# A change to a kernel

A Trainium2 kernel in raw Bass. Each change is traced through the code before it is run; then its result is given, and at the end why.

## The inputs

From the reference program:

~~~python
D_MODEL = 1024
BATCH = 1
SEQ = 256
DEPTH = 4
GRID_W = 64
CTX_LEN = 256
N_MIXERS = 3
N_RWKV = (DEPTH + 2) // 3
N_SSD = (DEPTH + 1) // 3
N_ATTN = DEPTH // 3
NORM_EPS = 1e-6
RW_HEAD = 64
RW_HEADS = D_MODEL // RW_HEAD
RW_DECAY_LORA = 64
RW_A_LORA = 64
RW_GATE_LORA = 128
RW_GN_EPS = 64e-5
SSD_INNER = 2 * D_MODEL
SSD_HEAD = 64
SSD_HEADS = SSD_INNER // SSD_HEAD
SSD_GROUPS = 8
SSD_STATE = 128
SSD_CONV = 3
SSD_CHUNK = 64
SSD_CONV_DIM = SSD_INNER + 2 * SSD_GROUPS * SSD_STATE
SSD_IN_DIM = SSD_INNER + SSD_CONV_DIM + 2 * SSD_HEADS
AT_HEADS = 16
AT_KV_HEADS = 4
AT_HEAD = 64
AT_WINDOW = 128
AT_BLOCK = 128
ROPE_BASE = 10000.0
FFN_DIM = 2816
FFN_CONV = 3
kernel_name = 'hybrid_rwkv_ssd_swa_flow_backbone'
~~~

The reference program's inputs, by name, type and shape:

~~~text
x: float32 [1, 256, 1024]
c: float32 [1, 1024]
ctx: float32 [1, 256, 1024]
c_ctx: float32 [1024]
ada_w: float32 [4, 1024, 6144]
ada_b: float32 [4, 6144]
norm1_g: float32 [4, 1024]
norm2_g: float32 [4, 1024]
ffn_w_in: float32 [4, 1024, 5632]
ffn_conv: float32 [4, 3, 5632]
ffn_w_out: float32 [4, 2816, 1024]
final_g: float32 [1024]
rw_mu: float32 [2, 6, 1024]
rw_wr: float32 [2, 1024, 1024]
rw_wk: float32 [2, 1024, 1024]
rw_wv: float32 [2, 1024, 1024]
rw_wo: float32 [2, 1024, 1024]
rw_w0: float32 [2, 2, 1024]
rw_w1: float32 [2, 2, 1024, 64]
rw_w2: float32 [2, 2, 64, 1024]
rw_a0: float32 [2, 2, 1024]
rw_a1: float32 [2, 2, 1024, 64]
rw_a2: float32 [2, 2, 64, 1024]
rw_g1: float32 [2, 1024, 128]
rw_g2: float32 [2, 128, 1024]
rw_kk: float32 [2, 1024]
rw_ka: float32 [2, 1024]
rw_rk: float32 [2, 16, 64]
rw_ln_g: float32 [2, 1024]
rw_ln_b: float32 [2, 1024]
ssd_w_in: float32 [1, 1024, 6208]
ssd_conv_w: float32 [1, 3, 4096]
ssd_conv_b: float32 [1, 4096]
ssd_dt_bias: float32 [1, 2, 32]
ssd_a_log: float32 [1, 2, 32]
ssd_d: float32 [1, 32]
ssd_norm_g: float32 [1, 2048]
ssd_w_out: float32 [1, 2048, 1024]
at_w_qkv: float32 [1, 1024, 1536]
at_w_o: float32 [1, 1024, 1024]
at_sink: float32 [1, 16]
~~~

## The kernel

This version passes the check below. Parts that the changes do not touch are left out, as marked.

~~~python
from contextlib import ExitStack, contextmanager
import concourse.bass as bass
from concourse import mybir
P = 128
D = 1024
KD = D // P
CTX = 256
SEQ = 256
T = CTX + SEQ
SEG = 256
NCH = T // P
DEPTH = 4
F = 2816
# ... lines 14 to 20 stand in the diff
LOG_W = 0.6065306597126334
MID = 38.8
HEADS = 16
SSD_IN = 6208
INNER = 2048
NEG = -1.0e30
ORDER = [[0, 1, 2, 3], [1, 0, 3, 2]]
# ... lines 28 to 31 left out
CONST = ["ident", "mean", "blk", "cent", "blkmean", "ones", "mask8", "lev8", "lev16", "lev32", "lev64",
# ... lines 33 to 35 left out
class Counts:
# ... lines 37 to 39 left out
    def mark(self, sem, label, n=1):
        name = getname(sem)
        self.now[name] = self.now.get(name, 0) + n
        assert label is None or label not in self.marks, label
        if label is not None:
            self.marks[label] = (name, self.now[name], self.loop_name)
        return n
    def at(self, label, i=None, back=0):
        if self.draft is None:
            return 1
        name, value, loop = self.draft.marks[label]
        if loop is None:
            return value
        step, trips = self.draft.loops[loop][name]
        if i is None:
            return value + (trips - 1) * step
        value -= back * step
        assert value >= 1, (label, value)
        return i * step + value
    def here(self, sem, i=None):
        name = getname(sem)
        value = self.now.get(name, 0)
# ... lines 62 to 65 left out
        step, _ = self.draft.loops[self.loop_name][name]
        return i * step + value
    def end(self, sem, stage):
        self.ends[(getname(sem), stage)] = self.now.get(getname(sem), 0)
    def ended(self, sem, stage):
        return 1 if self.draft is None else self.draft.ends.get((getname(sem), stage), 0)
    @contextmanager
    def loop(self, eng, name, trips):
        before = dict(self.now)
# ... lines 75 to 78 left out
        for sem, v in list(self.now.items()):
            step = v - before.get(sem, 0)
            if step:
                self.loops.setdefault(name, {})[sem] = (step, trips)
                self.now[sem] = before.get(sem, 0) + trips * step
def getname(sem):
    return sem if isinstance(sem, str) else sem.name
def program(nc, a, out, draft, scratch, layers=range(DEPTH), mixers=True, only=range(DEPTH)):
    C = Counts(draft)
    ctx = ExitStack()
    with ctx:
# ... lines 90 to 93 left out
        PS = ctx.enter_context(nc.psum_tensor("PS", [P, 8, 512], F32))
# ... lines 95 to 99 left out
        WORK = sb("WORK", WORK_N)
# ... lines 101 to 104 left out
        MC = sb("MC", 5)
        SC = sb("SC", KD, 2)
        SEGS = (slice(0, SEG), slice(SEG, T))
        def const(name, n=1):
            c = CONST.index(name)
            return K[:, c * P:(c + n) * P]
        pe_done = sem("pe_done")
        w_used = sem("w_used")
        act_done = sem("act_done")
        vec_done = sem("vec_done")
# ... lines 115 to 128 left out
        w2_used = sem("w2_used")
        PROGRESS = (pe_done, w_used, act_done, vec_done, pool_done)
        pe, act, vec, pool, sp = nc.tensor, nc.scalar, nc.vector, nc.gpsimd, nc.sync
        def enter(eng, own, stage):
            for s in PROGRESS:
                if s not in own and C.ended(s, stage) > 0:
                    eng.wait_ge(s, C.ended(s, stage))
        def leave(own, stage):
            for s in own:
                C.end(s, stage)
        def v(ins, label=None, i=None):
            ins.then_inc(vec_done, C.mark(vec_done, label))
            vec.wait_ge(vec_done, C.here(vec_done, i))
        def s(ins, label=None, i=None):
            ins.then_inc(act_done, C.mark(act_done, label))
            act.wait_ge(act_done, C.here(act_done, i))
        def g(ins, label=None, i=None):
            ins.then_inc(pool_done, C.mark(pool_done, label))
            pool.wait_ge(pool_done, C.here(pool_done, i))
        def load_unit(i, label, *parts):
            slot = C.now.get("unit", 0) % 2
            sp.wait_ge(w_used, C.here("unit", i) + 1)
            sp.sem_inc(loads_started, 1)
            C.mark("unit", None)
            for n, (dst, src) in enumerate(parts):
                last = n == len(parts) - 1
                sp.dma_start(dst(WR[:, slot]), src).then_inc(
                    w_loaded[slot], C.mark(w_loaded[slot], label if last else None, 16))
        def rows(w):
            return w.rearrange("(k p) n -> p k n", p=P)
        def unit(w, k0, nk, c0, nc_=P):
            return (lambda slot: slot[:, 0:nk, 0:nc_], w[:, k0:k0 + nk, bass.ds(c0, nc_)])
        def use_unit(i, label, outs, rhs, nk, first, last, m=P):
            slot = C.now.get("w_unit_pe", 0) % 2
            C.mark("w_unit_pe", None)
            pe.wait_ge(w_loaded[slot], C.at(label, i))
            for k in range(nk):
                mm = pe.matmul(outs, WR[:, slot, k, 0:m], rhs(k), start=first and k == 0, stop=last and k == nk - 1)
            mm.then_inc(w_used, C.mark(w_used, label + ".used"))
# ... lines 168 to 188 left out
        def columns(b, c0, n):
            return PV[:, bass.ds(c0 + first_column[b], n)]
        def start_sp():
            sp.dma_start(K[:, :], a["consts"]).then_inc(vec_loaded, C.mark(vec_loaded, "consts", 16))
            for b, parts in enumerate(blocks):
                r = 0
                for n, part in enumerate(parts):
                    sp.dma_start(ST[r:r + part.shape[0], b, :], part).then_inc(
                        vec_loaded, C.mark(vec_loaded, "params" if (b, n) == (16, len(parts) - 1) else None, 16))
                    r += part.shape[0]
            sp.dma_start(XIN[:, 0:2, :], a["ctx"][0].rearrange("(c p) d -> p c d", p=P)).then_inc(
                in_loaded, C.mark(in_loaded, None, 16))
            sp.dma_start(XIN[:, 2:4, :], a["x"][0].rearrange("(c p) d -> p c d", p=P)).then_inc(
# ... lines 202 to 229 left out
        def start_vec():
            vec.memset(MC[:, :], 0.0).then_inc(vec_done, C.mark(vec_done, None, LEAD))
# ... lines 232 to 245 left out
        def ada_sp():
            enter(sp, (), "start")
            w = rows(a["ada_w"][0])
            with C.loop(sp, "ada", 2) as i:
                for q in range(3):
                    sp.wait_ge(*((pe_done, C.at("ada.2", i, 1)) if q == 2 else (vec_done, C.at(f"ada.acc{q}", i, 1))))
                    sp.sem_inc(loads_started, 1)
                    sp.dma_start(ADA[:, q], w[:, :, bass.ds(i * 1536 + q * 512, 512)]).then_inc(
# ... lines 254 to 283 left out
        def mod_rows(l, tile, n, ps, label, i):
            bias = columns(3 * l, tile, n).unsqueeze(2).broadcast_to([P, n, 2])
# ... lines 286 to 304 left out
        def ride_pool(tag, l, i, n, tile):
            pool.wait_ge(vec_done, C.at(f"{tag}.acc", i, 1))
            pool.sem_inc(loads_started, 1)
            pool.dma_start(AW[:, 0:KD * n * P].rearrange("p (k c) -> p k c", k=KD),
                           rows(a["ada_w"][l])[:, :, bass.ds(tile * P, n * P)]).then_inc(
# ... lines 310 to 418 left out
        def taps(dst, src, w0, w2, lo, label=None, i=None):
# ... lines 420 to 497 left out
        def end_sp():
            for c in range(2):
                sp.wait_ge(act_done, C.at(f"o{c}1"))
                sp.dma_start(out[0, c * P:(c + 1) * P, :], OUT[:, c, :]).then_inc(stored, C.mark(stored, None, 16))
            sp.wait_ge(stored, C.here(stored))
# ... lines 503 to 677 left out
        CP = WORK[:, 10368:10384].rearrange("p (k m) -> p k m", k=4)
# ... lines 679 to 708 left out
        def ssd_pe(l, lo):
# ... lines 710 to 718 left out
            with C.loop(pe, "ssd", 8) as i:
# ... lines 720 to 729 left out
                for c in range(NCH):
                    cs = slice(c * P, (c + 1) * P)
# ... lines 732 to 736 left out
                for c in range(NCH):
                    for d in range(2):
                        ch = ORDER[d][c]
                        cs = slice(ch * P, (ch + 1) * P)
                        if c < NCH - 1:
                            if c:
                                pe.wait_ge(vec_done, C.at(f"ssd.st{c - 1}{d}", i))
# ... lines 744 to 761 left out
        def ssd_act(l, lo):
# ... lines 763 to 770 left out
            with C.loop(act, "ssd", 8) as i:
                act.wait_ge(vec_done, C.at("ssd.cp", i))
                act.wait_ge(pe_done, C.at("ssd.ms", i, 1))
                for q in range(4):
                    act.wait_ge(w_used, C.at(f"ssd.w{q}.used", i))
                    s(act.activation(XS[:, q, :], PS[:, q, :], ACT.Identity, scale=CP[:, 1, q:q + 1],
                                     bias=CP[:, 3, q:q + 1]), f"ssd.c{q}", i)
# ... lines 778 to 783 left out
                for q in range(2):
                    act.wait_ge(pe_done, C.at(f"ssd.xt{q}", i))
                    s(act.activation(XT[:, :, q * P:(q + 1) * P], PS[:, 6 + q, :].rearrange("p (c f) -> p c f", c=NCH),
                                     ACT.Copy), f"ssd.xtok{q}", i)
                act.wait_ge(pe_done, C.at("ssd.xt2", i))
                s(act.activation(BT[:, :, :], PS[:, 0, :].rearrange("p (c f) -> p c f", c=NCH), ACT.Copy), "ssd.bt", i)
# ... lines 790 to 799 left out
                s(act.activation(SQG[:, :, :], YT_[:, :, :], ACT.Square), "ssd.sq", i)
                act.wait_ge(pe_done, C.at("ssd.ms", i))
                s(act.activation(RSG, PS[:, 6, :], ACT.Ln, bias=MC[:, 0:1]), None, i)
                s(act.activation(RSG, RSG, ACT.Exp, scale=-0.5), "ssd.rs", i)
            leave((act_done,), f"mix{l}")
        def ssd_vec(l, lo):
            enter(vec, (vec_done,), f"n1{l}")
            Z, E, R, S, S2, Q, DT, AC_ = DTw
            vec.wait_ge(side_loaded[1], C.at("ssd.params"))
            for h in range(2):
                ph = slice(64 * h, 64 * h + 64)
                v(vec.tensor_copy(DCOL[ph, :], DALL[ph, :].rearrange("p (m h) -> p h m", h=2)[:, h, :]))
            vec.wait_ge(w_used, C.at("ssd.wdt.used"))
            v(vec.tensor_scalar(Z, PS[0:64, 0, :], DTB, None, ALU.add), "ssd.z")
            vec.wait_ge(act_done, C.at("ssd.e"))
            v(vec.tensor_scalar(R, E, 2.0, None, ALU.add))
            v(vec.reciprocal(R, R))
            v(vec.tensor_tensor(S, E, R, ALU.mult))
            v(vec.tensor_tensor(S2, S, S, ALU.mult))
            v(vec.tensor_scalar(Q, S2, 1.0 / 15, None, ALU.mult))
            for n in (13, 11, 9, 7, 5, 3):
                v(vec.scalar_tensor_tensor(Q, Q, 1.0 / n, S2, ALU.add, ALU.mult))
            v(vec.scalar_tensor_tensor(Q, Q, 1.0, S, ALU.add, ALU.mult))
            v(vec.tensor_scalar(Z, Z, 0.0, None, ALU.max))
            v(vec.scalar_tensor_tensor(DT, Q, 2.0, Z, ALU.mult, ALU.add))
            vec.wait_ge(act_done, C.at("ssd.a"))
            v(vec.tensor_scalar(ALOG, ALOG, -1.0, None, ALU.mult))
            v(vec.tensor_scalar(S, DT, ALOG, None, ALU.mult))
            for c in range(NCH):
                cs = slice(c * P, (c + 1) * P)
                v(vec.tensor_tensor_scan(AC_[:, cs], const("ones")[0:64, :], S[:, cs], 0.0, ALU.mult, ALU.add))
            b3 = lambda ap: ap[32:64, :].rearrange("p (c t) -> p c t", c=NCH)
            v(vec.tensor_tensor(b3(Q), b3(AC_)[:, :, P - 1:P].broadcast_to([32, NCH, P]), b3(AC_), ALU.subtract))
            v(vec.tensor_tensor(b3(AC_), b3(Q), b3(S), ALU.add), "ssd.acs")
# ... lines 834 to 838 left out
            with C.loop(vec, "ssd", 8) as i:
                v(vec.tensor_copy(CP[:, :, 0:2], cw[:, :, bass.ds(i * 2, 2)]), None, i)
                v(vec.tensor_copy(CP[:, :, 2], cw[:, :, i + 16]), None, i)
                v(vec.tensor_copy(CP[:, :, 3], cw[:, :, i + 24]), None, i)
                for d in range(2):
                    v(vec.tensor_copy(ACG[:, :, d, :], ACST[:, :, bass.ds(i * 4 + 32 * d, 4)]), None, i)
                    v(vec.tensor_copy(DTG[:, :, d, :], DTT[:, :, bass.ds(i * 4 + 32 * d, 4)]), None, i)
                v(vec.tensor_copy(DG, DCOL[:, bass.ds(i * 2, 2)]), None, i)
# ... lines 847 to 851 left out
                for d in range(2):
                    ends = ACB[:, 4 * d:4 * d + 4, :].rearrange("p e (c t) -> p c e t", c=NCH)[:, :, :, END[d]]
                    v(vec.tensor_tensor(TE[:, d, :, :], ends, ACG[:, :, d, :], ALU.subtract),
# ... lines 855 to 858 left out
                for d in range(2):
                    v(vec.tensor_tensor(XDT[:, d, :, :].rearrange("p c (e f) -> p c e f", e=4), xt4,
                                        DTG[:, :, d, :].unsqueeze(3).broadcast_to([P, NCH, 4, 64]), ALU.mult), None, i)
                vec.wait_ge(act_done, C.at("ssd.te", i))
                for d in range(2):
                    v(vec.tensor_tensor(XTE[:, d, :, :].rearrange("p c (e f) -> p c e f", e=4),
                                        XDT[:, d, :, :].rearrange("p c (e f) -> p c e f", e=4),
                                        TE[:, d, :, :].unsqueeze(3).broadcast_to([P, NCH, 4, 64]), ALU.mult), None, i)
                vec.wait_ge(pe_done, C.at("ssd.cb", i))
                for d in range(2):
                    v(vec.tensor_tensor(CBM[:, d, :, :], PS[:, 1, :].rearrange("p (c t) -> p c t", c=NCH),
                                        const(f"gi{d}").unsqueeze(1).broadcast_to([P, NCH, P]), ALU.mult), None, i)
# ... lines 871 to 874 left out
                v(vec.tensor_tensor(FS[:, :, :], FS[:, :, :], XS[:, 3, :].unsqueeze(1).broadcast_to([P, 8, T]),
                                    ALU.mult), "ssd.xte", i)
                def segs(c, d):
                    ch = ORDER[d][c]
                    for e in range(4):
                        v(vec.tensor_scalar(SEGM[:, d, e, :], ACB[:, 4 * d + e, ch * P:(ch + 1) * P],
                                            ACG[:, ch, d, e:e + 1], 0.0, ALU.subtract, ALU.min),
                          f"ssd.sg{c}{d}" if e == 3 else None, i)
                def gather(c, d):
                    ch = ORDER[d][c]
                    cs = slice(ch * P, (ch + 1) * P)
                    if c < NCH - 1:
                        vec.wait_ge(pe_done, C.at(f"ssd.yo{c}{d}", i))
                        if c:
                            v(vec.tensor_tensor(STT_[:, d, :].rearrange("p (e f) -> p e f", e=4),
                                                STT_[:, d, :].rearrange("p (e f) -> p e f", e=4),
                                                CD[:, d, ch, :].unsqueeze(2).broadcast_to([P, 4, 64]), ALU.mult),
                              None, i)
                            v(vec.tensor_tensor(STT_[:, d, :], STT_[:, d, :], PS[:, 4 + d, 0:256], ALU.add),
                              f"ssd.st{c}{d}", i)
                        else:
                            v(vec.tensor_copy(STT_[:, d, :], PS[:, 4 + d, 0:256]), f"ssd.st{c}{d}", i)
# ... lines 897 to 899 left out
                    if c % 2 == 0:
                        v(vec.tensor_copy(YT_[:, :, cs], y), f"ssd.y{c}{d}", i)
                    else:
                        v(vec.tensor_tensor(YT_[:, :, cs], YT_[:, :, cs], y, ALU.add), f"ssd.y{c}{d}", i)
# ... lines 904 to 906 left out
                for n, (c, d) in enumerate(steps):
                    ch = ORDER[d][c]
# ... lines 909 to 911 left out
                    v(vec.tensor_tensor(MM_[:, d, :, :], SEGM[:, d, :, :],
                                        CBM[:, d, ch, :].unsqueeze(1).broadcast_to([P, 4, P]), ALU.mult),
# ... lines 914 to 919 left out
                for m in range(2):
                    v(vec.scalar_tensor_tensor(YT_[:, m, :], XS[:, m, :], DG[:, m:m + 1], YT_[:, m, :], ALU.mult,
                                               ALU.add), None, i)
# ... lines 923 to 933 left out
        def work(n):
            _w[0] += n
            assert _w[0] <= WORK_N
            return WORK[:, _w[0] - n:_w[0]]
        TH, AL, GS = work(512), work(512), work(512)
        W2S, A2S, G2S = work(P), work(P), work(P)
        SD = work(1024).rearrange("p (d t) -> p d t", d=2)
        AD = work(1024).rearrange("p (d t) -> p d t", d=2)
        AR = work(2048).rearrange("p (d n t) -> p d n t", d=2, n=2)
        ARS = work(2048).rearrange("p (d n t) -> p d n t", d=2, n=2)
        PN = work(1024).rearrange("p (d t) -> p d t", d=2)
        KK, KF, BV, YT, BS = (work(512) for _ in range(5))
        KBT = work(1024).rearrange("p (d c f) -> p d c f", d=2, c=NCH)
        BNT = work(1024).rearrange("p (d c f) -> p d c f", d=2, c=NCH)
# ... lines 948 to 954 stand in the diff
            BIG[:, 12288 + 512 * n:12800 + 512 * n] for n in range(16)] + [work(512) for _ in range(6)]
        GM1, GM2 = ([[free.pop(0).rearrange("p (d n t) -> p d n t", d=2, n=2) for h in range(2)] for c in range(NCH)]
                    for _ in range(2))
        XTR = [free.pop(0) for c in range(NCH)]
        NB = [{n: free.pop(0) for n in (0, 2, 3, 4, 5)} for e in range(2)]
# ... lines 960 to 962 left out
        MIXES = (("r", 0), ("k", 2), ("v", 3))
        LORA = (("w", 1), ("a", 4), ("g", 5))
        LEVELS = ("lev8", "lev16", "lev32", "lev64")
        def trip_order(staging):
            first = [("I", 0, 0), ("I", 0, 1), ("T", 0), ("I", 0, 2), ("T", 1)] + [("I", 0, n) for n in range(3, 12)]
# ... lines 968 to 978 stand in the diff
                steps[kind](i, tile, t, *n)
        def rwkv_sp(l):
            j, t, b = l // 3, f"r{l}", f"r{l}b"
            for name, w in (("r", "rw_wr"), ("k", "rw_wk"), ("v", "rw_wv")):
                w = rows(a[w][j])
                with C.loop(sp, t + name, 4) as i:
# ... lines 985 to 990 left out
            enter(sp, (), f"n1{l}")
            w2 = a["rw_w2"][j].rearrange("d r n -> (d r) n")
            a2 = a["rw_a2"][j].rearrange("d r n -> (d r) n")
            def load_w2(label, col):
                sp.dma_start(W2S, w2[:, bass.ds(col, P)]).then_inc(side_loaded[3], C.mark(side_loaded[3], None, 16))
                sp.dma_start(A2S, a2[:, bass.ds(col, P)]).then_inc(side_loaded[3], C.mark(side_loaded[3], label, 16))
            def load_g2(label, col):
                sp.dma_start(G2S, a["rw_g2"][j][:, bass.ds(col, P)]).then_inc(g2_loaded, C.mark(g2_loaded, label, 16))
            load_w2(f"{t}p.s2", 0)
            with C.loop(sp, b, KD - 1) as i:
                sp.wait_ge(pe_done, C.at(f"{b}.gate", i, 1))
                sp.sem_inc(loads_started, 1)
                load_g2(f"{b}.g2", i * P)
                sp.wait_ge(w2_used, C.at(f"{b}.wa", i, 1))
                sp.sem_inc(loads_started, 1)
                load_w2(f"{b}.s2", i * P + P)
            sp.wait_ge(pe_done, C.at(f"{b}.gate"))
            load_g2(f"{t}z.g2", (KD - 1) * P)
            proj_sp(f"mo{l}", a["rw_wo"][j], 1)
        def rwkv_pe(l, lo):
# ... lines 1011 to 1024 left out
            def gram_kk(i, t, c, banks):
                for h in range(2):
                    hs = slice(64 * h, 64 * h + 64)
                    for d in range(2):
                        ch = ORDER[d][c]
                        cs = slice(ch * P, (ch + 1) * P)
                        mm = pe.matmul(PS[:, banks[h], 256 * d:256 * d + 256], AD[hs, d, cs], AR[hs, d, :, cs],
                                       start=True, stop=True)
                mm.then_inc(pe_done, C.mark(pe_done, f"{t}.g1{c}"))
            def gram_rest(i, t, c, banks):
                for h in range(2):
                    hs = slice(64 * h, 64 * h + 64)
                    for d in range(2):
                        ch = ORDER[d][c]
                        cs = slice(ch * P, (ch + 1) * P)
                        mm = pe.matmul(PS[:, 4 + h, d * P:(d + 1) * P], AR[hs, d, 0, cs], AD[hs, d, cs], start=True,
# ... lines 1041 to 1045 left out
                for h in range(2):
                    hs = slice(64 * h, 64 * h + 64)
                    for d in range(2):
                        ch = ORDER[d][c]
                        cs = slice(ch * P, (ch + 1) * P)
                        mm = pe.matmul(PS[:, banks[h], 256 * d:256 * d + 256], SD[hs, d, cs], AR[hs, d, :, cs],
                                       start=True, stop=True)
                mm.then_inc(pe_done, C.mark(pe_done, f"{t}.g2{c}"))
            def four(bank, lhs, rhs):
                for q in range(4):
                    qs = slice(q * P, (q + 1) * P)
                    mm = pe.matmul(PS[:, bank, qs], lhs[:, qs], rhs[:, qs], start=True, stop=True)
                return mm
            def invert(i, tile, t, pair, n):
# ... lines 1060 to 1071 left out
                elif n == 1:
# ... lines 1073 to 1077 left out
                elif n == 2:
# ... lines 1079 to 1083 left out
                elif n == 3:
# ... lines 1085 to 1088 left out
                elif n % 2 == 0:
                    m = (n - 4) // 2
                    for e, c in two:
                        pe.wait_ge(vec_done, C.at(f"{t}.xv{m}{c}", i))
                        x = NB[e][2 + m % 2]
                        for q in range(4):
                            qs = slice(q * P, (q + 1) * P)
                            mm = pe.transpose(PS[:, IB[e][1], qs], x[:, qs], const("ident"))
# ... lines 1097 to 1100 left out
                    m = (n - 5) // 2
                    for e, c in two:
                        pe.wait_ge(vec_done, C.at(f"{t}.yv{m}{c}", i))
                        pe.wait_ge(act_done, C.at(f"{t}.xt{m}{c}", i))
                        mm = four(IB[e][0], *((XTR[c], NB[e][0]) if m < 3 else (NB[e][0], XTR[c])))
                        mm.then_inc(pe_done, C.mark(pe_done, f"{t}.xx{m}{c}"))
# ... lines 1107 to 1118 stand in the diff
                    for h, d, ch, hs in hd:
                        q = 2 * h + d
                        mm = pe.matmul(PS[:, 2, 64 * q:64 * q + 64], XTR[c][:, q * P:(q + 1) * P], WS[:, h, d, :],
                                       start=True, stop=True)
# ... lines 1123 to 1137 stand in the diff
                if n == 0:
                    pe.wait_ge(vec_done, C.at(f"{t}.gm1", i))
                    srcs = ((0, SD[:, 0]), (1, SD[:, 1]), (2, AD[:, 0]), (3, AD[:, 1]))
                else:
                    pe.wait_ge(act_done, C.at(f"{t}.t2e", i))
                    pe.matmul(PS[:, 1, :], const("blk"), BS, start=True, stop=True).then_inc(
                        pe_done, C.mark(pe_done, f"{t}.bs"))
                    srcs = ((0, YT),)
                for bank, src in srcs:
                    for c in range(NCH):
# ... lines 1148 to 1170 stand in the diff
                pe.wait_ge(primed, C.at(f"{t0}b.prod1", i, 1) if staging else C.at(f"{t0}b.prod1"))
# ... lines 1172 to 1177 stand in the diff
                pe.matmul(PS[:, 6, :], const("cent"), YT, start=True, stop=True).then_inc(
                    pe_done, C.mark(pe_done, f"{t}.ce"))
# ... lines 1180 to 1186 stand in the diff
            trip(None, KD - 1, f"{t0}z", False)
            pe.wait_ge(vec_done, C.at(f"{t0}z.out"))
            proj_pe(f"mo{l}", lambda k: RKV[:, 0, k, lo:T], 1, lo)
            leave((pe_done, w_used), f"mix{l}")
        def rwkv_act(l, lo):
            t0 = f"r{l}"
            enter(act, (act_done,), f"n1{l}")
            for n, (name, m) in enumerate(MIXES):
                with C.loop(act, t0 + name, 4) as i:
                    for q in range(2):
                        act.wait_ge(w_used, C.at(f"{t0}.{name}{q}.used", i))
                        s(act.activation(RKV[:, n, i * 2 + q, :], PS[:, q, :], ACT.Copy), f"{t0}.{name}e{q}", i)
            for n, (dst, func) in enumerate(((TH, ACT.Tanh), (AL, ACT.Copy), (GS, ACT.Sigmoid))):
# ... lines 1200 to 1202 left out
            def invert(i, tile, t, pair, n):
                two = [(e, 2 * pair + e) for e in range(2)]
                cp = lambda dst, e, k, label: s(act.activation(dst, PS[:, IB[e][k], :], ACT.Copy), label, i)
                for e, c in two:
# ... lines 1207 to 1209 left out
                    elif n == 2:
                        act.wait_ge(pe_done, C.at(f"{t}.x1{c}", i))
                        cp(NB[e][3], e, 1, f"{t}.d4{c}")
                    elif n >= 4 and n % 2 == 0:
                        m = (n - 4) // 2
                        act.wait_ge(pe_done, C.at(f"{t}.tr{m}{c}", i))
                        cp(XTR[c], e, 1, f"{t}.xt{m}{c}")
# ... lines 1217 to 1223 stand in the diff
                    for bank, dst in enumerate((KBT[:, 0], KBT[:, 1], BNT[:, 0], BNT[:, 1])):
                        act.wait_ge(pe_done, C.at(f"{t}.t0{bank}", i))
                        s(act.activation(dst.rearrange("p c f -> p (c f)"), PS[:, bank, :], ACT.Copy),
                          {1: f"{t}.t2e", 3: f"{t}.t4e"}.get(bank), i)
                else:
                    act.wait_ge(pe_done, C.at(f"{t}.t10", i))
                    s(act.activation(VTK[:, :, :].rearrange("p c f -> p (c f)"), PS[:, 0, :], ACT.Copy),
                      f"{t}.vt", i)
# ... lines 1232 to 1253 stand in the diff
                        ends = ARS[:, d, 1, :].rearrange("p (c t) -> p c t", c=NCH)[:, :, END_R[d]]
                        s(act.activation(PCTS[:, d, :], ends, ACT.Exp, scale=-LOG_W), None, i)
                    act.activation(ARS[:, :, :, :], ARS[:, :, :, :], ACT.Exp, scale=-LOG_W, bias=MC[:, 2:3]).then_inc(
                        staged, C.mark(staged, f"{t}.staged"))
                    act.wait_ge(staged, C.at(f"{t}.staged", i))
            steps = {"I": invert, "C": chunk, "T": turn, "S": stage}
            def trip(i, tile, t, staging):
                act.wait_ge(vec_done, C.at(f"{t0}b.out", i, 1) if staging else C.at(f"{t0}b.out"))
                s(act.activation(YT, RKV[:, 2, tile, :], ACT.Copy), f"{t}.vc", i)
                play(steps, i, tile, t, staging)
                act.wait_ge(pe_done, C.at(f"{t}.gate", i))
                s(act.activation(NB[0][3], PS[:, 3, :], ACT.Copy), f"{t}.ge", i)
                act.wait_ge(pe_done, C.at(f"{t}.ce", i))
                s(act.activation(NB[0][0], PS[:, 6, :], ACT.Square), f"{t}.ysq", i)
# ... lines 1268 to 1274 stand in the diff
            trip(None, KD - 1, f"{t0}z", False)
            leave((act_done,), f"mix{l}")
        def rwkv_pool(l):
            t0 = f"r{l}"
            if l == 0:
# ... lines 1280 to 1283 left out
            def kept(i, c, dst, mask, label):
                for h in range(2):
                    g(pool.tensor_tensor(dst[:, 256 * h:256 * h + 256].rearrange("p (q t) -> p q t", q=2),
                                         GM1[c][h][:, :, 0, :], const(mask).unsqueeze(1).broadcast_to([P, 2, P]),
                                         ALU.mult), label if h else None, i)
            def prime(i, t):
                pool.wait_ge(primed, C.at(f"{t}.kkn", i))
                pool.tensor_tensor(AR[:, :, 0, :], ARS[:, :, 0, :], KK.unsqueeze(1).broadcast_to([P, 2, T]),
# ... lines 1292 to 1312 left out
        def rwkv_vec(l, lo):
# ... lines 1314 to 1318 left out
            v(vec.tensor_tensor(d2[:, :, 1:SEG - 1], h2[:, :, 0:SEG - 2], h2[:, :, 2:SEG], ALU.add))
            v(vec.tensor_copy(d2[:, :, 0:1], h2[:, :, 1:2]))
            v(vec.tensor_copy(d2[:, :, SEG - 1:SEG], h2[:, :, SEG - 2:SEG - 1]))
            v(vec.scalar_tensor_tensor(d2[:, :, :], d2[:, :, :], 0.5, h2[:, :, :], ALU.mult, ALU.subtract))
            last = None
            for name, m in MIXES + LORA:
                if last:
                    vec.wait_ge(w_used, C.at(last))
                for k in range(KD):
                    v(vec.scalar_tensor_tensor(XM[:, k, :], DX[:, k, :], columns(B, 8 * m + k, 1), Hk[:, k, :],
                                               ALU.mult, ALU.add), f"{t0}.mix{m}" if k == KD - 1 else None)
# ... lines 1330 to 1338 left out
            both = lambda ap: ap.unsqueeze(1).broadcast_to([P, 2, T])
            def invert(i, tile, t, pair, n):
# ... lines 1341 to 1343 left out
                if n == 0:
                    for e, c in two:
                        b1, b2 = ((0, 1), (2, 3)) if e == 0 else ((6, 7), (0, 1))
                        vec.wait_ge(pe_done, C.at(f"{t}.g1{c}", i))
                        for h in range(2):
                            v(vec.tensor_tensor(flat(GM1[c][h]), PS[:, b1[h], :], const("gs0", 4), ALU.mult), None, i)
                        vec.wait_ge(pe_done, C.at(f"{t}.gt{c}", i))
                        for h in range(2):
                            v(vec.tensor_tensor(NB[e][0][:, 256 * h:256 * h + 256], PS[:, 4 + h, 0:256],
                                                const("gt0", 2), ALU.mult), f"{t}.ga{c}" if h else None, i)
                        vec.wait_ge(pe_done, C.at(f"{t}.g2{c}", i))
                        for h in range(2):
                            v(vec.tensor_tensor(flat(GM2[c][h]), PS[:, b2[h], :], const("gs0", 4), ALU.mult),
                              f"{t}.gm{c}" if h else None, i)
                for e, c in two:
                    if n == 1:
                        vec.wait_ge(pe_done, C.at(f"{t}.d2{c}", i))
                        v(vec.tensor_copy(NB[e][2], bank(e, 0)), None, i)
                        v(vec.tensor_tensor(quad(NB[e][4]), quad(NB[e][2]),
                                            const("ident").unsqueeze(1).broadcast_to([P, 4, P]), ALU.add),
                          f"{t}.u2{c}", i)
                    elif n == 2:
                        vec.wait_ge(pe_done, C.at(f"{t}.x1{c}", i))
                        v(vec.tensor_tensor(NB[e][0], bank(e, 0), NB[e][4], ALU.add), f"{t}.x1v{c}", i)
                    elif n == 3:
                        vec.wait_ge(pe_done, C.at(f"{t}.x2{c}", i))
                        v(vec.tensor_tensor(NB[e][2], bank(e, 0), NB[e][0], ALU.add), f"{t}.xv0{c}", i)
                    elif n >= 4 and n % 2 == 0:
# ... lines 1372 to 1374 left out
                    elif n >= 5:
                        m = (n - 5) // 2
                        vec.wait_ge(pe_done, C.at(f"{t}.xx{m}{c}", i))
                        if m < 3:
                            v(vec.tensor_tensor(NB[e][2 + (m + 1) % 2], bank(e, 0), NB[e][2 + m % 2], ALU.add),
                              f"{t}.xv{m + 1}{c}", i)
                        else:
                            v(vec.tensor_tensor(XTR[c], bank(e, 0), XTR[c], ALU.add), f"{t}.xf{c}", i)
            def chunk(i, tile, t, c, n):
                if n == 1:
                    vec.wait_ge(pe_done, C.at(f"{t}.u{c}", i))
                    v(vec.tensor_copy(US[:, :, :, :].rearrange("p h d f -> p (h d f)"), PS[:, 2, 0:256]),
# ... lines 1387 to 1411 stand in the diff
                    v(vec.tensor_tensor(BV, RKV[:, 2, tile, :], PS[:, 1, :], ALU.mult), f"{t}.bv", i)
            def stage(i, tile, t, n):
                if n == 0:
                    nxt = tile if t.endswith("p") else tile + 1
                    v(vec.tensor_copy(PCN[:, 0:9], columns(B, 48, 72).rearrange("p (n c) -> p n c", c=8)[:, :, nxt]),
# ... lines 1417 to 1434 stand in the diff
                v(vec.tensor_copy(PCT[:, :, :], PCTS[:, :, :]), None, i)
                vec.tensor_tensor(KK, KK, KF, ALU.mult).then_inc(primed, C.mark(primed, f"{t}.kkn"))
                vec.wait_ge(primed, C.at(f"{t}.kkn", i))
                v(vec.tensor_scalar(SD[:, :, :], AD[:, :, :], PCN[:, 5:6], PCN[:, 9:10], ALU.mult, ALU.add), None, i)
                v(vec.tensor_tensor(AD[:, :, :], AD[:, :, :], both(KK), ALU.mult), None, i)
                v(vec.scalar_tensor_tensor(AD[:, :, :], AD[:, :, :], -1.0, PN[:, :, :], ALU.mult, ALU.mult), None, i)
                vec.tensor_tensor(AR[:, :, 1, :], ARS[:, :, 1, :], both(RKV[:, 0, nxt, :]), ALU.mult).then_inc(
                    primed, C.mark(primed, f"{t}.prod1"))
                v(vec.tensor_tensor(SD[:, :, :], SD[:, :, :], both(RKV[:, 1, nxt, :]), ALU.mult), None, i)
                v(vec.tensor_tensor(BS, SD[:, 0, :], SD[:, 1, :], ALU.add), None, i)
                vec.tensor_tensor(SD[:, :, :], SD[:, :, :], PN[:, :, :], ALU.mult).then_inc(
                    primed, C.mark(primed, f"{t}.prod"))
                v(vec.scalar_tensor_tensor(BS, BS, PCN[:, 6:7], RKV[:, 0, nxt, :], ALU.mult, ALU.mult), None, i)
            def trip(i, tile, t, staging):
                v(vec.tensor_copy(PC, PCN), None, i)
                play(steps, i, tile, t, staging)
                if staging:
                    prime(i, tile + 1, t)
                vec.wait_ge(act_done, C.at(f"{t}.ry", i))
                v(vec.tensor_tensor(YT, NB[0][2], PS[:, 6, :], ALU.mult), None, i)
                v(vec.tensor_scalar(YT, YT, PC[:, 7:8], PC[:, 8:9], ALU.mult, ALU.add), None, i)
                v(vec.tensor_tensor(YT, YT, BV, ALU.add), None, i)
# ... lines 1457 to 1462 stand in the diff
            trip(None, KD - 1, f"{t0}z", False)
            proj_vec(f"mo{l}", l, 1, lo)
            leave((vec_done,), f"mix{l}")
        MIX = {}
        MIX[2] = {'sp': attn_sp, 'pe': attn_pe, 'act': attn_act, 'vec': attn_vec, 'pool': attn_pool}
        MIX[1] = {'sp': ssd_sp, 'pe': ssd_pe, 'act': ssd_act, 'vec': ssd_vec, 'pool': ssd_pool}
        MIX[0] = MIX[3] = {'sp': rwkv_sp, 'pe': rwkv_pe, 'act': rwkv_act, 'vec': rwkv_vec, 'pool': rwkv_pool}
# ... lines 1470 to 1477 left out
        def _(sp):
            start_sp()
            ada_sp()
            for l in layers:
                if mixers and l in MIX:
                    MIX[l]["sp"](l)
# ... lines 1484 to 1486 left out
        def _(pool):
# ... lines 1488 to 1492 left out
        def _(pe):
# ... lines 1494 to 1504 left out
        def _(act):
# ... lines 1506 to 1515 left out
        def _(vec):
# ... lines 1517 to 1530 left out
def shape_constants():
# ... lines 1532 to 1534 left out
    same = lambda n: (r // n == c // n).astype(f)
    level = lambda n: ((r // (2 * n) == c // (2 * n)) & (r // n != c // n)).astype(f)
    m = {"ident": np.eye(P, dtype=f), "mean": np.full((P, P), 1.0 / D, f), "blk": same(64),
         "cent": np.eye(P, dtype=f) - same(64) / 64, "blkmean": same(64) / 64, "ones": np.ones((P, P), f),
# ... lines 1539 to 1555 left out
    dup = [np.zeros((P, P), f) for _ in range(2)]
# ... lines 1557 to 1566 left out
def kernel(**inputs):
# ... lines 1568 to 1571 left out
    consts, attn, _, _ = shape_constants()
# ... lines 1573 to 1585 left out
    _, _, draft = build(None)
    nc, arrays, _ = build(draft)
# ... lines 1588 to 1590 left out
~~~

## The check

Each version is built for the chip and then run in the instruction-level simulator with its race detector on. The run must end, and the outputs must be finite and agree with the reference within bounds. A version can fail by a data race, a semaphore race, a deadlock, NaN or inf, wrong values, a read of memory that it has not written, or a refusal by the build. The simulator fills memory that was never written with NaN and refuses most reads of bytes that still belong to an earlier tile.

## Change 1, to the kernel above

~~~diff
--- before.py
+++ after.py
@@ -14,7 +14,7 @@
 NF = F // P
 NMOD = 6 * D // P
 EPS = 1e-6
-WORK_N = 18272
+WORK_N = 18400
 GN_EPS = 64e-5
 KK_EPS = 1e-12
 LEAD = 256
@@ -948,7 +948,7 @@
         VTK = work(512).rearrange("p (c f) -> p c f", c=NCH)
         WS = work(256).rearrange("p (h d f) -> p h d f", h=2, d=2)
         US = work(256).rearrange("p (h d f) -> p h d f", h=2, d=2)
-        STR = work(128).rearrange("p (d f) -> p d f", d=2)
+        STR = [work(128).rearrange("p (d f) -> p d f", d=2) for _ in range(2)]
         PCT, PCTS = (work(8).rearrange("p (d c) -> p d c", d=2) for _ in range(2))
         PC, PCN = work(10), work(10)
         free = [H[:, 512 * n:512 * n + 512] for n in range(8)] + [
@@ -968,11 +968,11 @@
             chunks01 = [("C", c, n) for c in range(2) for n in range(3)]
             second = [("I", 1, 0), ("I", 1, 1)]
             for n in range(2, 12):
-                second += chunks01[n - 2:n - 1] + [("I", 1, n)]
-            third = [("C", 2, 0), ("C", 2, 1), ("C", 2, 2), ("C", 3, 0), ("C", 3, 1), ("C", 3, 2)]
-            if staging:
-                third = [("S", 0), third[0], ("S", 1), third[1], ("S", 2), third[2], ("S", 3), third[3], third[4],
-                         ("S", 4), third[5]]
+                second += chunks01[n - 2:n - 1]
+                if staging and n < 8:
+                    second += [("S", n - 2)]
+                second += [("I", 1, n)]
+            third = [("C", c, n) for c in (2, 3) for n in range(3)]
             return first + second + third
         def play(steps, i, tile, t, staging):
             for kind, *n in trip_order(staging):
@@ -1107,12 +1107,12 @@
             def chunk(i, tile, t, c, n):
                 hd = [(h, d, ORDER[d][c], slice(64 * h, 64 * h + 64)) for h in range(2) for d in range(2)]
                 if n == 0:
-                    pe.wait_ge(vec_done, C.at(f"{t}." + {0: "gm3", 2: "xf3"}.get(c, f"y{c - 1}"), i))
+                    pe.wait_ge(vec_done, C.at(f"{t}." + {0: "gm3", 2: "xf3"}.get(c, f"st{c - 1}"), i))
                     for h, d, ch, hs in hd:
-                        o = PS[:, h, 64 * d:64 * d + 64]
+                        o = PS[:, 1 + h, 384 + 64 * d:448 + 64 * d]
+                        mm = pe.matmul(o, GM2[c][h][:, d, 0, :], VTK[:, ch, hs], start=True, stop=c == 0)
                         if c:
-                            pe.matmul(o, AR[hs, d, 0, ch * P:(ch + 1) * P], STR[hs, d, :], start=True, stop=False)
-                        mm = pe.matmul(o, GM2[c][h][:, d, 0, :], VTK[:, ch, hs], start=c == 0, stop=True)
+                            mm = pe.matmul(o, AR[hs, d, 0, ch * P:(ch + 1) * P], STR[c % 2][hs, d, :], start=False, stop=True)
                     mm.then_inc(pe_done, C.mark(pe_done, f"{t}.w{c}"))
                 elif n == 1:
                     pe.wait_ge(act_done, C.at(f"{t}.ws{c}", i))
@@ -1123,15 +1123,17 @@
                     mm.then_inc(pe_done, C.mark(pe_done, f"{t}.u{c}"))
                 else:
                     pe.wait_ge(vec_done, C.at(f"{t}.us{c}", i))
+                    if c < NCH - 1:
+                        for h, d, ch, hs in hd:
+                            o = PS[hs, 2, 256 + 64 * d:320 + 64 * d]
+                            pe.matmul(o, KBT[:, d, ch, hs], VTK[:, ch, hs], start=True, stop=False)
+                            mm = pe.matmul(o, BNT[:, d, ch, hs], US[:, h, d, :], start=False, stop=True)
+                        mm.then_inc(pe_done, C.mark(pe_done, f"{t}.sp{c}"))
                     for h, d, ch, hs in hd:
-                        if c < NCH - 1:
-                            o = PS[hs, 3, 64 * d:64 * d + 64]
-                            pe.matmul(o, KBT[:, d, ch, hs], VTK[:, ch, hs], start=True, stop=False)
-                            pe.matmul(o, BNT[:, d, ch, hs], US[:, h, d, :], start=False, stop=True)
-                        o = PS[hs, h, d * P:(d + 1) * P]
+                        o = PS[hs, 0, d * P:(d + 1) * P]
                         pe.matmul(o, VTK[:, ch, hs], GM2[c][h][:, d, 1, :], start=True, stop=False)
                         if c:
-                            pe.matmul(o, STR[hs, d, :], AR[hs, d, 1, ch * P:(ch + 1) * P], start=False, stop=False)
+                            pe.matmul(o, STR[c % 2][hs, d, :], AR[hs, d, 1, ch * P:(ch + 1) * P], start=False, stop=False)
                         mm = pe.matmul(o, US[:, h, d, :], GM1[c][h][:, d, 1, :], start=False, stop=True)
                     mm.then_inc(pe_done, C.mark(pe_done, f"{t}.yp{c}"))
             def turn(i, tile, t, n):
@@ -1148,23 +1150,26 @@
                         mm = pe.transpose(PS[:, bank, c * P:(c + 1) * P], src[:, c * P:(c + 1) * P], const("ident"))
                     mm.then_inc(pe_done, C.mark(pe_done, f"{t}.t{n}{bank}"))
             def stage(i, tile, t, n):
+                def low_rank(w, x, d):
+                    ds = slice(64 * d, 64 * d + 64)
+                    return pe.matmul(PS[:, 3, :], w[ds, :], x[ds, :], start=True, stop=True)
                 if n == 0:
                     if not t.endswith("p"):
-                        pe.wait_ge(vec_done, C.at(f"{t}.xf3", i))
+                        pe.wait_ge(vec_done, C.at(f"{t}.gm3", i))
                     pe.wait_ge(side_loaded[3], C.at(f"{t}.s2", i))
-                    for d in range(2):
-                        ds = slice(64 * d, 64 * d + 64)
-                        mm = pe.matmul(PS[:, 4 + d, :], W2S[ds, :], TH[ds, :], start=True, stop=True)
-                    mm.then_inc(pe_done, C.mark(pe_done, f"{t}.pw"))
+                    low_rank(W2S, TH, 0).then_inc(pe_done, C.mark(pe_done, f"{t}.pw0"))
                 elif n == 1:
+                    pe.wait_ge(act_done, C.at(f"{t}.s0", i))
+                    low_rank(W2S, TH, 1).then_inc(pe_done, C.mark(pe_done, f"{t}.pw1"))
+                elif n == 2:
                     pe.wait_ge(act_done, C.at(f"{t}.s1", i))
-                    for d in range(2):
-                        ds = slice(64 * d, 64 * d + 64)
-                        mm = pe.matmul(PS[:, 4 + d, :], A2S[ds, :], AL[ds, :], start=True, stop=True)
-                    mm.then_inc(w2_used, C.mark(w2_used, f"{t}.wa"))
-                elif n == 2:
-                    pe.wait_ge(act_done, C.at(f"{t}.sa", i))
-                    pe.matmul(PS[:, 4, :], const("blk"), KK, start=True, stop=True).then_inc(
+                    low_rank(A2S, AL, 0).then_inc(pe_done, C.mark(pe_done, f"{t}.pa"))
+                elif n == 3:
+                    pe.wait_ge(act_done, C.at(f"{t}.sa0", i))
+                    low_rank(A2S, AL, 1).then_inc(w2_used, C.mark(w2_used, f"{t}.wa"))
+                elif n == 4:
+                    pe.wait_ge(act_done, C.at(f"{t}.sa1", i))
+                    pe.matmul(PS[:, 3, :], const("blk"), KK, start=True, stop=True).then_inc(
                         pe_done, C.mark(pe_done, f"{t}.kks"))
             steps = {"I": invert, "C": chunk, "T": turn, "S": stage}
             def trip(i, tile, t, staging):
@@ -1172,6 +1177,8 @@
                 pe.wait_ge(kk_rows, C.at(f"{t0}b.ar0", i, 1) if staging else C.at(f"{t0}b.ar0"))
                 play(steps, i, tile, t, staging)
                 pe.wait_ge(g2_loaded, C.at(f"{t}.g2", i))
+                if staging:
+                    pe.wait_ge(act_done, C.at(f"{t}.kkl", i))
                 pe.matmul(PS[:, 3, :], G2S, GS, start=True, stop=True).then_inc(
                     pe_done, C.mark(pe_done, f"{t}.gate"))
                 pe.wait_ge(vec_done, C.at(f"{t}.y3", i))
@@ -1180,7 +1187,7 @@
                 pe.wait_ge(act_done, C.at(f"{t}.ysq", i))
                 pe.matmul(PS[:, 7, :], const("blkmean"), NB[0][0], start=True, stop=True).then_inc(
                     pe_done, C.mark(pe_done, f"{t}.post"))
-            for n in range(3):
+            for n in range(5):
                 stage(None, 0, f"{t0}p", n)
             with C.loop(pe, f"{t0}b", KD - 1) as i:
                 trip(i, i, f"{t0}b", True)
@@ -1217,7 +1224,7 @@
             def chunk(i, tile, t, c, n):
                 if n == 0:
                     act.wait_ge(pe_done, C.at(f"{t}.w{c}", i))
-                    s(act.activation(WS[:, :, :, :].rearrange("p h d f -> p h (d f)"), PS[:, 0:2, 0:P], ACT.Copy),
+                    s(act.activation(WS[:, :, :, :].rearrange("p h d f -> p h (d f)"), PS[:, 1:3, 384:512], ACT.Copy),
                       f"{t}.ws{c}", i)
             def turn(i, tile, t, n):
                 if n == 0:
@@ -1232,22 +1239,17 @@
             def stage(i, tile, t, n):
                 if n == 0:
                     act.wait_ge(vec_done, C.at(f"{t}.kf", i))
-                    s(act.activation(KK, KF, ACT.Square), f"{t}.kk2", i)
-                elif n == 1:
-                    act.wait_ge(pe_done, C.at(f"{t}.pw", i))
-                    for d in range(2):
-                        s(act.activation(SD[:, d, :], PS[:, 4 + d, :], ACT.Sigmoid, bias=PCN[:, d:d + 1]),
-                          f"{t}.s{d}", i)
-                elif n == 2:
-                    act.wait_ge(w2_used, C.at(f"{t}.wa", i))
-                    for d in range(2):
-                        s(act.activation(AD[:, d, :], PS[:, 4 + d, :], ACT.Sigmoid, bias=PCN[:, 2 + d:3 + d]),
-                          f"{t}.sa" if d else None, i)
-                elif n == 3:
+                    s(act.activation(KK, KF, ACT.Square), None, i)
+                if n < 4:
+                    act.wait_ge(*((w2_used, C.at(f"{t}.wa", i)) if n == 3
+                                  else (pe_done, C.at(f"{t}." + ("pw0", "pw1", "pa")[n], i))))
+                    s(act.activation((SD, AD)[n // 2][:, n % 2, :], PS[:, 3, :], ACT.Sigmoid, bias=PCN[:, n:n + 1]),
+                      f"{t}." + ("s0", "s1", "sa0", "sa1")[n], i)
+                elif n == 4:
                     act.wait_ge(pe_done, C.at(f"{t}.kks", i))
-                    s(act.activation(KK, PS[:, 4, :], ACT.Ln, bias=MC[:, 4:5]), None, i)
+                    s(act.activation(KK, PS[:, 3, :], ACT.Ln, bias=MC[:, 4:5]), f"{t}.kkl", i)
                     s(act.activation(KK, KK, ACT.Exp, scale=-0.5), None, i)
-                elif n == 4:
+                elif n == 5:
                     act.wait_ge(vec_done, C.at(f"{t}.sums", i))
                     s(act.activation(PN[:, :, :], ARS[:, :, 1, :], ACT.Exp, scale=LOG_W, bias=MC[:, 3:4]), None, i)
                     for d in range(2):
@@ -1268,7 +1270,7 @@
                 act.wait_ge(pe_done, C.at(f"{t}.post", i))
                 s(act.activation(NB[0][2], PS[:, 7, :], ACT.Ln, bias=MC[:, 1:2]), None, i)
                 s(act.activation(NB[0][2], NB[0][2], ACT.Exp, scale=-0.5), f"{t}.ry", i)
-            for n in range(5):
+            for n in range(6):
                 stage(None, 0, f"{t0}p", n)
             with C.loop(act, f"{t0}b", KD - 1) as i:
                 trip(i, i, f"{t0}b", True)
@@ -1387,25 +1389,25 @@
                       f"{t}.us{c}", i)
                 if n < 2:
                     return
-                vec.wait_ge(pe_done, C.at(f"{t}.yp{c}", i))
                 if c < NCH - 1:
-                    s3 = PS[:, 3, 0:P].rearrange("p (d f) -> p d f", d=2)
+                    vec.wait_ge(pe_done, C.at(f"{t}.sp{c}", i))
+                    s3 = PS[:, 2, 256:384].rearrange("p (d f) -> p d f", d=2)
+                    new = STR[(c + 1) % 2]
                     if c:
-                        v(vec.tensor_tensor(STR[:, :, :], STR[:, :, :], s3, ALU.add), None, i)
+                        v(vec.tensor_tensor(new, STR[c % 2], s3, ALU.add), None, i)
                     for d in range(2):
                         ch = ORDER[d][c]
-                        v(vec.tensor_scalar(STR[:, d, :], STR[:, d, :] if c else s3[:, d, :], PCT[:, d, ch:ch + 1],
-                                            None, ALU.mult), None, i)
-                for h in range(2):
-                    hs = slice(64 * h, 64 * h + 64)
-                    for d in range(2):
-                        ch = ORDER[d][c]
-                        y, ps = YT[hs, ch * P:(ch + 1) * P], PS[hs, h, d * P:(d + 1) * P]
-                        label = f"{t}.y{c}" if (h, d) == (1, 1) else None
-                        if c % 2 == 0:
-                            v(vec.tensor_copy(y, ps), label, i)
-                        else:
-                            v(vec.tensor_tensor(y, y, ps, ALU.add), label, i)
+                        v(vec.tensor_scalar(new[:, d, :], new[:, d, :] if c else s3[:, d, :], PCT[:, d, ch:ch + 1],
+                                            None, ALU.mult), f"{t}.st{c}" if d else None, i)
+                vec.wait_ge(pe_done, C.at(f"{t}.yp{c}", i))
+                for d in range(2):
+                    ch = ORDER[d][c]
+                    y, ps = YT[:, ch * P:(ch + 1) * P], PS[:, 0, d * P:(d + 1) * P]
+                    label = f"{t}.y{c}" if d else None
+                    if c % 2 == 0:
+                        v(vec.tensor_copy(y, ps), label, i)
+                    else:
+                        v(vec.tensor_tensor(y, y, ps, ALU.add), label, i)
             def turn(i, tile, t, n):
                 if n == 1:
                     vec.wait_ge(pe_done, C.at(f"{t}.bs", i))
@@ -1417,18 +1419,21 @@
                       None, i)
                     v(vec.tensor_scalar(PCN[:, 9:10], PCN[:, 5:6], -1.0, 1.0, ALU.mult, ALU.add), None, i)
                     v(vec.tensor_scalar(KF, RKV[:, 1, nxt, :], PCN[:, 4:5], None, ALU.mult), f"{t}.kf", i)
-                elif n == 2:
-                    for d in range(2):
-                        vec.wait_ge(act_done, C.at(f"{t}.s{d}", i))
-                        for c in range(NCH):
-                            cs = slice(c * P, (c + 1) * P)
-                            v(vec.tensor_tensor_scan(ARS[:, d, 1, cs], const("ones"), SD[:, d, cs], 0.0, ALU.mult,
-                                                     ALU.add), None, i)
-                    v(vec.tensor_tensor(ARS[:, 0, 0, :], ARS[:, 0, 1, :], SD[:, 0, :], ALU.subtract), None, i)
-                    c4 = lambda ap: ap.rearrange("p (c t) -> p c t", c=NCH)
-                    v(vec.tensor_tensor(c4(ARS[:, 1, 0, :]), c4(ARS[:, 1, 1, :])[:, :, P - 1:P].broadcast_to([P, NCH, P]),
-                                        c4(ARS[:, 1, 1, :]), ALU.subtract), None, i)
-                    v(vec.tensor_tensor(ARS[:, 1, 1, :], ARS[:, 1, 0, :], SD[:, 1, :], ALU.add), f"{t}.sums", i)
+                elif n in (2, 3):
+                    d = n - 2
+                    vec.wait_ge(act_done, C.at(f"{t}.s{d}", i))
+                    for c in range(NCH):
+                        cs = slice(c * P, (c + 1) * P)
+                        v(vec.tensor_tensor_scan(ARS[:, d, 1, cs], const("ones"), SD[:, d, cs], 0.0, ALU.mult,
+                                                 ALU.add), None, i)
+                    if d == 0:
+                        v(vec.tensor_tensor(ARS[:, 0, 0, :], ARS[:, 0, 1, :], SD[:, 0, :], ALU.subtract), None, i)
+                    else:
+                        c4 = lambda ap: ap.rearrange("p (c t) -> p c t", c=NCH)
+                        v(vec.tensor_tensor(c4(ARS[:, 1, 0, :]),
+                                            c4(ARS[:, 1, 1, :])[:, :, P - 1:P].broadcast_to([P, NCH, P]),
+                                            c4(ARS[:, 1, 1, :]), ALU.subtract), None, i)
+                        v(vec.tensor_tensor(ARS[:, 1, 1, :], ARS[:, 1, 0, :], SD[:, 1, :], ALU.add), f"{t}.sums", i)
             steps = {"I": invert, "C": chunk, "T": turn, "S": stage}
             def prime(i, nxt, t):
                 vec.wait_ge(staged, C.at(f"{t}.staged", i))
@@ -1457,6 +1462,7 @@
                 v(vec.tensor_tensor(RKV[:, 0, tile, :], YT, NB[0][3], ALU.mult), f"{t}.out", i)
             stage(None, 0, f"{t0}p", 0)
             stage(None, 0, f"{t0}p", 2)
+            stage(None, 0, f"{t0}p", 3)
             prime(None, 0, f"{t0}p")
             with C.loop(vec, f"{t0}b", KD - 1) as i:
                 trip(i, i, f"{t0}b", True)
~~~

### Trace

1. Hunks in order.
- `WORK_N` 18272 to 18400; `STR` becomes two 128-column buffers.
- `trip_order`: stages S0..S5 move from `third` into `second`, before `("I", 1, n)`.
- PE chunk 0: waits `st{c-1}` in place of `y{c-1}`, output moves to `PS[:, 1 + h, 384:512]`, order of the two matmuls swapped.
- PE chunk 2: state product to `PS[hs, 2, 256:384]` with new mark `sp{c}`; y product to bank 0 for both heads.
- PE stage: five steps, all into bank 3; S0 waits `gm3` in place of `xf3`.
- PE trip: waits `kkl` before the gate matmul into bank 3.
- ACT chunk 0 reads `PS[:, 1:3, 384:512]`; ACT stage has six steps reading bank 3.
- VEC chunk 2: waits `sp{c}`, writes `STR[(c + 1) % 2]`, marks `st{c}`, then waits `yp{c}` and reads bank 0.
- VEC stage split into n=2 and n=3; prologues extended.

2. Space: growth of 128 columns matches the second `work(128)`; `assert _w[0] <= WORK_N` holds. The SBUF total cannot be formed from the printed lines.

3. New order with staging: I1.0, I1.1, C00, S0, I1.2, C01, S1, I1.3, C02, S2, I1.4, C10, S3, I1.5, C11, S4, I1.6, C12, S5, I1.7 .. I1.11, C20, C21, C22, C30, C31, C32. The values of `IB` are left out; old chunks used banks 0..3 between the inversion steps of pair 1.

4. Bank 3 chain. PE S0 writes (`pw0`), ACT reads (`s0`), PE S1 waits `s0`; S2 waits `s1`, S3 waits `sa0`, S4 waits `sa1`; the gate waits `kkl`. PE S0 waits `gm3`, which follows VEC's earlier Gram reads of bank 3 because `v()` waits on its own increment. ACT's read `ge` of the previous trip precedes `ysq`, which PE waits on before `post`. In trip `z` the gate follows PE's `ysq` wait of the last loop trip. The chain is closed at each link.

5. Are `SD`, `AD`, `KK` overwritten early? ACT S0 writes `SD[:, 0, :]` after `pw0`, which follows `gm3`, which follows `g2{3}`, PE's last Gram read of `SD`. The Trainium skill (PSUM — Partial Sum Buffer) states that matmuls start and complete in program order, so the T0 transposes and all Gram reads of `AD` lie before `pw0`. VEC's `prime` reads of `KK` come before `kf` in VEC's waited sequence; PE waits `kk_rows` for the pool's read at trip start, and VEC's `kf` follows waits on `pe_done` of this trip. No early write.

6. `ARS`, `PN`, `PCN`: VEC S2 writes `ARS` after the previous `prime` (`prod1`, waited on by PE) and after `ar0`. ACT S5 waits `sums`, marked in VEC S3, earlier in the order. `PCN` is rewritten in VEC S0 after `v(vec.tensor_copy(PC, PCN))`. PE S4 reads `KK` after `sa1`, which follows the Square through `s()`. No wait points forward in the order, so no cycle arises here; the `s2` load waits `wa` of the previous trip.

7. `STR` buffers. c=0: VEC writes `STR[1]` from `s3`. c=1: PE reads `STR[1]` after `st0`; VEC writes `STR[0]` = `STR[1]` + `s3`. c=2: PE reads `STR[0]` after `xf3`, later than `st1` on VEC; VEC writes `STR[1]` after `sp2`, later than `yp1`, PE's last read of it. c=3: PE reads `STR[1]` after `st2`. Every read has a writer first.

8. Accumulation flags in C c0. Each `o` is a complete group, `start=True` then `start=False`, before the next `start=True` in that bank. Cleared bits in bank 2 leave data intact, and the `u` and `sp` groups each begin with `start=True`. In bank 0 the groups per (h, d) also run whole. No open group is cut.

9. Bank 2, chunk c. PE C c0 writes columns 384..511 after `st{c-1}`, VEC's last read of `s3`. ACT reads it after `w{c}`; PE C c1 writes 0..255 after `ws{c}`; VEC reads after `u{c}`; PE writes 256..383 after `us{c}`; VEC reads after `sp{c}` while PE goes on to bank 0 only. PE's next bank 2 write waits `st{c}`. Closed for c=0..2. For c=0 of a new trip, `gm3` follows every VEC read of the earlier trip.

10. Bank 0: does the dropped `y{c-1}` wait expose VEC's read? PE's next write of bank 0 is in C (c)2, behind `us{c}`, which VEC marks after `y{c-1}` in its waited sequence. Closed, as long as the inversion steps of pair 1 stay off bank 0; `IB` is left out, and the old code kept chunk results in banks 0..3 across those same steps.

11. Bank 1 at C00: VEC's reads of `b2 = (0, 1)` for c=3 end at `gm3`, which PE waits on. At later chunks ACT's read `ws{c-1}` was waited on by PE in C (c-1)1. `bs` in bank 1 is read by VEC at T1, before `gm3`. Ordered.

12. Row tiles inside PE C c0. For c≥1 the group is a 128-row matmul (`GM2`, `VTK[:, ch, hs]`) followed by a 64-row matmul from partitions `hs`. h=0 goes to bank 1 and h=1 to bank 2, so the two 64-row tiles target different banks. For h=1, d=0,1: full, rows 64..127, full, rows 64..127, all in bank 2, a single row tile of that mode.

13. Row tiles inside PE C c2. The middle matmul `pe.matmul(o, STR[c % 2][hs, d, :], AR[hs, d, 1, ...])` has 64 rows starting at 64·h. Before, h chose the bank: `PS[hs, h, ...]`. Now both heads write bank 0: h=0 from rows 0..63 into partitions 0..63, h=1 from rows 64..127 into partitions 64..127, with no semaphore between them. Is this a collision? The Trainium skill (PSUM — Partial Sum Buffer) quotes the vendor that different row tiles may not access one bank at the same time, while its measured error concerns one bank × quadrant, and it reports different quadrants of one bank running clean. Here the quadrants are 0-1 against 2-3, disjoint. Between the two 64-row matmuls stand two 128-row matmuls (`US` for h=0, d=1, then `VTK` for h=1, d=0), whose rows overlap both. By the quadrant rule the pair is closed; by the whole-bank wording it stays a risk.

14. Row tiles in `low_rank`: d=0 and d=1 write the same bank 3 and all quadrants, and the waits on `s0` and `sa0` separate them.

15. Engine pairs on one bank. VEC reads bank 0 (`y{c}`) while ACT may read banks 1..2 (`ws{c+1}`): different banks. VEC reads bank 2 for `st{c}` before PE's `w{c+1}`, hence before ACT's read. At C20 PE waits `xf3`, after `y1`. After C32 the gate uses bank 3 and `ce` waits `y3`. No overlap.

16. Semaphores and operands. New marks on `pe_done`, `act_done` and `vec_done` have one incrementing engine each and are counted by `C.mark`; the removed labels `kk2`, `pw`, `sa` have no printed waiter left. `vec.tensor_tensor(new, STR[c % 2], s3, ...)` passes full [128, 2, 64] views of `WORK`, one PSUM input, both SBUF operands at partition 0. All PSUM writes are fp32 within one bank.

17. Weighing. No fault is certain on the printed lines. The riskiest new access is PE writing bank 0 from two row tiles in C c2, kept apart by the disjoint `hs` partitions in `o = PS[hs, 0, d * P:(d + 1) * P]`; next is VEC's bank 0 read, closed by `pe.wait_ge(vec_done, C.at(f"{t}.us{c}", i))`. If either fails, a race report would come first; the forecast is a pass.

Verdict before the run: it passes the check (chance of passing: 66 in 100).

### Result

The version passed the check.

## Why change 1 passed

A near version failed with a data race:

~~~text
PsumBankConflict: PSUM bank conflict (core 0): PE WRITE(PS) and the earlier PE WRITE(PS) both use PSUM bank 1, partitions 0-31, and nothing orders them: the earlier instruction is PE instruction #714 and engine PE is only synchronized with PE instructions through #685. PSUM collision: two Tensor Engine matmuls from different row tiles (stationary operands at SBUF partitions 0 and 64, tiling mode 64x128) write the same PSUM bank quadrant (partitions 0-127 and 0-127) without ordering. The PE array runs different row tiles of one tiling mode concurrently; on trn2 this is NRT error 1004 (PSUM_COLLISION) at 4 or more fp32 columns per matmul and silently wrong sums at 1-2 columns.
[cut]
~~~

From that version to this one:

~~~diff
--- before.py
+++ after.py
@@ -1110,6 +1110,5 @@
                     pe.wait_ge(vec_done, C.at(f"{t}." + {0: "gm3", 2: "xf3"}.get(c, f"st{c - 1}"), i))
                     for h, d, ch, hs in hd:
-                        q = 2 * h + d
-                        o = PS[:, 1, 64 * q:64 * q + 64]
+                        o = PS[:, 1 + h, 384 + 64 * d:448 + 64 * d]
                         mm = pe.matmul(o, GM2[c][h][:, d, 0, :], VTK[:, ch, hs], start=True, stop=c == 0)
                         if c:
@@ -1226,5 +1225,5 @@
                 if n == 0:
                     act.wait_ge(pe_done, C.at(f"{t}.w{c}", i))
-                    s(act.activation(WS[:, :, :, :].rearrange("p h d f -> p (h d f)"), PS[:, 1, 0:256], ACT.Copy),
+                    s(act.activation(WS[:, :, :, :].rearrange("p h d f -> p h (d f)"), PS[:, 1:3, 384:512], ACT.Copy),
                       f"{t}.ws{c}", i)
             def turn(i, tile, t, n):
~~~

The weakest place is PE's `chunk` step `n == 0`. For `c` ≥ 1, `pe.matmul(o, AR[hs, d, 0, ch * P:(ch + 1) * P], STR[c % 2][hs, d, :], ...)` has a 64-row stationary operand at partition 0 for h=0 and at partition 64 for h=1. It writes all 128 output partitions, and no wait stands inside the `hd` loop.

The message states the rule: two row tiles of one tiling mode must not write one bank quadrant unordered. The line `o = PS[:, 1 + h, 384 + 64 * d:448 + 64 * d]` gives each head its own bank, 1 or 2, as `PS[:, h, ...]` did with banks 0 and 1 before the change.

The near version wrote `PS[:, 1, 64 * q:64 * q + 64]`, so both heads shared bank 1. Its message names bank 1, stationary partitions 0 and 64 and mode 64x128; of the matmuls that the diff moves, only the `AR` matmuls of h=0 and h=1 fit. Disjoint columns and the 128-row `GM2` matmul between them did not order them.

In `n == 2` both heads share bank 0 on disjoint `hs` partitions, which the message's quadrant rule allows. The Trainium skill (PSUM — Partial Sum Buffer) quotes the vendor as barring row tiles from the whole bank, a wider rule. That case on a chip is not run.

The trace in hindsight. Step 12 decided it: one bank per head. Step 1 is inexact: `third` held only S0..S4 before, and of ACT's six stage steps only five read bank 3, since `n == 5` reads `ARS`. Step 9 is false in "PE's next bank 2 write waits `st{c}`": after c=1 it waits `xf3`, which VEC marks later than `st1`, so the order still holds. Step 13's "different quadrants of one bank running clean" was measured for two different engines, not for two TensorE row tiles. The matmuls it counts in between are no safeguard to rely on, since one such stood in the failing near version. The pass settles step 13 for the simulator only. Steps 10 and 11 rested on the left-out `IB`, steps 5 and 6 on the left-out pool mark `ar0`; the run reported no race there.

To carry over. When a change repacks matmul outputs into fewer PSUM banks, list each matmul's stationary start partition and output partitions. Two row tiles of one tiling mode that write one bank quadrant need separate banks or quadrants, or a wait or an explicit drain between them, whatever their columns.
